# A change to a kernel

A Trainium2 kernel in raw Bass. Each change is traced through the code before it is run; then its result is given, and at the end why.

## The inputs

From the reference program:

~~~python
D_MODEL = 1024
BATCH = 1
SEQ = 1024
DEPTH = 2
DEC_BATCH = 8
DEC_SEQ = 4
PAST_LEN = 8192
PAGE_SIZE = 128
N_EVEN = (DEPTH + 1) // 2
N_ODD = DEPTH // 2
MLA_HEADS = 8
MLA_NOPE = 64
MLA_ROPE = 32
MLA_V = 64
MLA_Q_LORA = 384
MLA_KV_LORA = 256
MLA_WIDTH = MLA_HEADS * MLA_V
MLA_SCALE = (MLA_NOPE + MLA_ROPE) ** -0.5
ROPE_THETA = 10000.0
S5_GROUPS = 32
S5_GROUP_CH = 16
S5_STATE = 64
S5_WIDTH = S5_GROUPS * S5_GROUP_CH
NSA_HEADS = 16
NSA_KV_GROUPS = 2
NSA_REP = NSA_HEADS // NSA_KV_GROUPS
NSA_HEAD_DIM = 64
NSA_WIDTH = NSA_HEADS * NSA_HEAD_DIM
NSA_KV_WIDTH = NSA_KV_GROUPS * NSA_HEAD_DIM
NSA_BLOCK = 64
NSA_TOPK = 16
NSA_WINDOW = 512
NSA_QCHUNK = 64
NSA_SCALE = NSA_HEAD_DIM ** -0.5
FORCED_BONUS = float(NSA_REP + 1)
Q_BLOCK = 128
EPS = 1e-6
EVEN_SIZES = (MLA_Q_LORA, MLA_KV_LORA, MLA_ROPE, MLA_WIDTH, S5_WIDTH, S5_WIDTH)
EVEN_IN = sum(EVEN_SIZES)
ODD_SIZES = (NSA_WIDTH,) + (NSA_KV_WIDTH,) * 6 + (3 * NSA_HEADS, NSA_WIDTH)
ODD_IN = sum(ODD_SIZES)
~~~

The reference program's inputs, by name, type and shape:

~~~text
x_prompt: float32 [1, 1024, 1024]
x_sample: float32 [8, 4, 1024]
cache_mla: float32 [1, 640, 128, 288]
state_s5: float32 [1, 8, 32, 64, 2]
cache_nsa_kv: float32 [1, 640, 128, 4, 2, 64]
state_nsa_win: float32 [1, 8, 512, 2, 2, 64]
page_table: int32 [8, 64]
norm_even: float32 [1, 1024]
w_in_even: float32 [1, 1024, 2208]
mla_g_q: float32 [1, 384]
mla_g_kv: float32 [1, 256]
mla_w_uq: float32 [1, 384, 8, 96]
mla_w_uk: float32 [1, 256, 8, 64]
mla_w_uv: float32 [1, 256, 8, 64]
s5_lambda_re: float32 [1, 32, 64]
s5_lambda_im: float32 [1, 32, 64]
s5_log_dt: float32 [1, 32]
s5_b_re: float32 [1, 32, 64, 16]
s5_b_im: float32 [1, 32, 64, 16]
s5_c_re: float32 [1, 32, 16, 64]
s5_c_im: float32 [1, 32, 16, 64]
s5_d: float32 [1, 32, 16]
s5_w_glu: float32 [1, 512, 512]
s5_b_glu: float32 [1, 512]
w_out_even: float32 [1, 1024, 1024]
norm_odd: float32 [1, 1024]
w_in_odd: float32 [1, 1024, 2864]
nsa_pe_k: float32 [1, 64, 64]
nsa_pe_v: float32 [1, 64, 64]
nsa_phi1_k: float32 [1, 4096, 64]
nsa_phi2_k: float32 [1, 64, 64]
nsa_phi1_v: float32 [1, 4096, 64]
nsa_phi2_v: float32 [1, 64, 64]
w_out_odd: float32 [1, 1024, 1024]
norm_final: float32 [1024]
~~~

## The kernel

This version passes the check below. Parts that the changes do not touch are left out, as marked.

~~~python
from contextlib import ExitStack
import numpy as np
import concourse.bass as bass
import concourse.mybir as mybir
F32 = mybir.dt.float32
I32 = mybir.dt.int32
ALU = mybir.AluOpType
ACT = mybir.ActivationFunctionType
AX = mybir.AxisListType.X
ds = bass.ds
P = 128
D_MODEL, SEQ, DB, DT = 1024, 1024, 8, 4
NS = DB * DT
NTOK = SEQ + NS
NTILE = SEQ // P
# ... lines 16 to 92 left out
        S = {n: cleared(nc, ctx, "ev_s_" + n) for n in names}
# ... lines 94 to 162 left out
                    link = Chain(dve, S["dv"])
                    dve.wait_ge(S["ss"], 1)
                    nc.vector.tensor_scalar(st[:n, 1:2], st[:n, 0:1], 1.0 / D_MODEL, EPS, ALU.mult, ALU.add).then_inc(S["ms"], 1)
                    dve.wait_ge(S["sd"], 1)
                    nc.vector.reciprocal(st[:n, 3:4], st[:n, 2:3]).then_inc(S["rs"], 1)
                    dve.wait_ge(S["rs"], 1)
                    nc.vector.tensor_scalar(h[:n], x[:n], st[:n, 3:4], None, ALU.mult).then_inc(S["rs"], 1)
                    dve.wait_ge(S["T"], 1)
                    for b in range(2):
                        nc.vector.tensor_tensor(hT[:, 4 * b:4 * b + 4, :n], bank[:, b, :4 * n].rearrange("p (k t) -> p k t", k=4),
                                                g[:, 4 * b:4 * b + 4].unsqueeze(2).broadcast_to((P, 4, n)), ALU.mult).then_inc(S["hT"], 1)
                    dve.wait_ge(S["tok"], 1)
                    nc.vector.tensor_copy(low[:n, 0:512], bank[:n, 2, :]).then_inc(S["low"], 1)
                    nc.vector.tensor_copy(low[:n, 512:LOW], bank[:n, 3, 0:LOW - 512]).then_inc(S["low"], 1)
                    dve.wait_ge(S["ss2"], 2)
                    link(nc.vector.tensor_scalar(st[:n, 6:7], st[:n, 4:5], 1.0 / QL, EPS, ALU.mult, ALU.add))
                    nc.vector.tensor_scalar(st[:n, 7:8], st[:n, 5:6], 1.0 / KVL, EPS, ALU.mult, ALU.add).then_inc(S["ms"], 1)
                    dve.wait_ge(S["low"], 2)
                    hr = ROPE // 2
                    x1, x2 = low[:n, QL + KVL:QL + KVL + hr], low[:n, QL + KVL + hr:LOW]
                    nc.vector.tensor_tensor(rt[:n, 0], x1, trig[:n, 0], ALU.mult)
                    nc.vector.tensor_tensor(rt[:n, 1], x2, trig[:n, 1], ALU.mult)
                    nc.vector.tensor_tensor(rt[:n, 2], x1, trig[:n, 1], ALU.mult)
                    link(nc.vector.tensor_tensor(rt[:n, 3], x2, trig[:n, 0], ALU.mult))
                    nc.vector.tensor_tensor(rows[:n, KVL:KVL + hr], rt[:n, 0], rt[:n, 1], ALU.subtract)
                    link(nc.vector.tensor_tensor(rows[:n, KVL + hr:ROW], rt[:n, 2], rt[:n, 3], ALU.add))
                    dve.wait_ge(S["sd"], 2)
                    link(nc.vector.reciprocal(st[:n, 6:8], st[:n, 4:6]))
                    nc.vector.tensor_scalar(cqn[:n], low[:n, 0:QL], st[:n, 6:7], None, ALU.mult).then_inc(S["cqn"], 1)
                    nc.vector.scalar_tensor_tensor(out=rows[:n, 0:KVL], in0=low[:n, QL:QL + KVL], scalar=st[:n, 7:8],
                                                   in1=gkv[:n], op0=ALU.mult, op1=ALU.mult).then_inc(S["rows"], 1)
                    dve.wait_ge(S["fm"], 2)
                    for e in range(4):
                        src = bank[:, 5, e * n:(e + 1) * n]
                        if prompt:
                            nc.vector.tensor_copy(uS[:, e, :].rearrange("p (j k) -> p j k", j=CH), src.rearrange("p (k j) -> p j k", j=CH)).then_inc(S["u"], 1)
                        else:
                            nc.vector.tensor_copy(uS[:, e, :n].rearrange("p (t b) -> p t b", t=DT), src.rearrange("p (b t) -> p t b", t=DT)).then_inc(S["u"], 1)
                    dve.wait_ge(S["T2"], 1)
                    nc.vector.tensor_tensor(cqT[:, :, ds(tok0, n)], bank[:, 7, :3 * n].rearrange("p (k t) -> p k t", k=3),
                                            gq[:].unsqueeze(2).broadcast_to((P, 3, n)), ALU.mult)
                    nc.vector.tensor_copy(ckvT[:, :, ds(tok0, n)], bank[:, 0, :2 * n].rearrange("p (k t) -> p k t", k=2))
                    link(nc.vector.tensor_copy(krT[NOPE:QD, ds(tok0, n)], bank[NOPE:QD, 0, 2 * n:3 * n]))
        with nc.Fori(0, NTILE) as i:
            tile(P, i * P, True, i)
            next_iteration(nc, S.values())
        tile(NS, SEQ, False, None)
def attention(nc, c, block, S, buf, units, qT, kdim):
    bank = c["bank"]
    p, pT, nmax, den, rden = (buf[k] for k in ("p", "pT", "nmax", "den", "rden"))
    n = len(units)
    side = buf.get("side", {})
    def width(u):
        return units[u]["nblk"] * P
    def scores_ps(u):
        return bank[:, 2 * (u % 2):2 * (u % 2) + 2, :].rearrange("p a b -> p (a b)")
    pT_ps = bank[:, 4:6, :].rearrange("p a b -> p (a b)")
    def o_ps(u):
        return bank[:, 6, (u % 2) * HD:(u % 2 + 1) * HD]
    @block.tensor
    def _(pe):
        def scores(u):
            unit = units[u]
            if buf["qk_ready"]:
                pe.wait_ge(S["qk"], buf["qk_ready"])
            if u >= 2:
                pe.wait_ge(S["exp"], u - 1)
            w = width(u)
            for lo in range(0, w, 512):
                hi = min(w, lo + 512)
                t = nc.tensor.matmul(scores_ps(u)[:, lo:hi], qT[:kdim, unit["q0"]:unit["q0"] + P], unit["kT"][:, lo:hi], start=True, stop=True)
            t.then_inc(S["sc"], 1)
        def values(u):
            unit = units[u]
            pe.wait_ge(S["exp"], u + 1)
            if u >= 1:
                pe.wait_ge(S["pT"], u)
            for b in range(unit["nblk"]):
                t = nc.tensor.transpose(pT_ps[:, b * P:(b + 1) * P], p[:, u % 2, b * P:(b + 1) * P], c["ident"][:])
            t.then_inc(S["tr"], 1)
# ... lines 243 to 250 stand in the diff
            t.then_inc(S["pv"], 1)
        buf["pe_before"](pe)
        scores(0)
        for u in range(n):
            if ("pe", u) in side:
                side["pe", u](pe)
            if u + 1 < n:
                scores(u + 1)
            values(u)
            if u >= 1:
                weighted(u - 1)
        weighted(n - 1)
    @block.scalar
    def _(act):
        for u in range(n):
            act.wait_ge(S["mx"], u + 1)
            if u >= 2:
                act.wait_ge(S["tr"], u - 1)
                act.wait_ge(S["rd"], u - 1)
            nc.scalar.activation(p[:, u % 2, :width(u)], scores_ps(u)[:, :width(u)], ACT.Exp, bias=nmax[:, u % 2:u % 2 + 1],
                                 accum_out=den[:, u % 2:u % 2 + 1]).then_inc(S["exp"], 1)
            if ("act", u) in side:
                side["act", u](act)
    @block.vector
    def _(dve):
        link = Chain(dve, S["dv"])
        def maximum(u):
            dve.wait_ge(S["sc"], u + 1)
            for lo, m in units[u]["masks"]:
                link(nc.vector.tensor_tensor(scores_ps(u)[:, lo:lo + P], scores_ps(u)[:, lo:lo + P], m, ALU.add))
# ... lines 281 to 286 stand in the diff
                dve.wait_ge(S["pv"], u - 1)
            nc.vector.tensor_copy(pT[:, u % 2, :width(u)], pT_ps[:, :width(u)]).then_inc(S["pT"], 1)
        def out(u):
            dve.wait_ge(S["pv"], u + 1)
            dve.wait_ge(S["rd"], u + 1)
            units[u]["finish"](o_ps(u), rden[:, u % 2:u % 2 + 1], link).then_inc(S["o"], 1)
        buf["dve_before"](dve, link)
        maximum(0)
        for u in range(n):
            if ("dve", u) in side:
# ... lines 297 to 305 stand in the diff
def mla_prompt(nc, a, d, c, act_t):
    cqT, ckvT, krT, oa, qlat, qrope = (act_t[k] for k in ("cqT", "ckvT", "krT", "oa", "qlat", "qrope"))
    bank = c["bank"]
    with ExitStack() as ctx:
        ctx.callback(nc.all_engine_barrier)
        def sb(name, shape):
            return ctx.enter_context(nc.sbuf_tensor(name, shape, F32))
        cosT = sb("mp_cos", [P, NTOK])
        sinT = sb("mp_sin", [P, NTOK])
        rt = sb("mp_rt", [P, 2, 512])
        wq = sb("mp_wq", [P, 3, QD + ROPE])
        wk = sb("mp_wk", [P, 2, NOPE])
        wkT = sb("mp_wkT", [NOPE, 2, P])
        wv = sb("mp_wv", [P, 2, MV])
        qT = sb("mp_qT", [P, NTOK])
        v = sb("mp_v", [P, NTILE, MV])
        buf = {"p": sb("mp_p", [P, 2, SEQ]), "pT": sb("mp_pT", [P, 2, SEQ]), "nmax": sb("mp_nmax", [P, 2]),
               "den": sb("mp_den", [P, 2]), "rden": sb("mp_rden", [P, 2])}
        S = {n: cleared(nc, ctx, "mp_s_" + n) for n in ["tab", "w", "pre", "ev"] + ATT_SEMS}
        half = ROPE // 2
        with nc.Block() as block:
            @block.sync
            def _(sp):
                sp.dma_start(cosT[NOPE:QD], a["c_rope_cosT"]).then_inc(S["tab"], 16)
                sp.dma_start(sinT[NOPE:QD], a["c_rope_sinT"]).then_inc(S["tab"], 16)
                sp.wait_ge(S["tab"], 32)
        with nc.Fori(0, MH) as h:
            with nc.Block() as block:
                @block.sync
                def _(sp):
                    uq = a["mla_w_uq"][0].rearrange("(k p) h e -> p k h e", p=P)
                    sp.dma_start(wq[:, :, 0:QD], uq[:, :, ds(h, 1), :].rearrange("p k h e -> p k (h e)")).then_inc(S["w"], 16)
                    for lo, src in ((QD, NOPE + half), (QD + half, NOPE)):
                        sp.dma_start(wq[:, :, lo:lo + half], uq[:, :, ds(h, 1), src:src + half].rearrange("p k h e -> p k (h e)")).then_inc(S["w"], 16)
                    for dst, src in ((wk, a["mla_w_uk"]), (wv, a["mla_w_uv"])):
                        sp.dma_start(dst[:], src[0].rearrange("(k p) h e -> p k h e", p=P)[:, :, ds(h, 1), :].rearrange("p k h e -> p k (h e)")).then_inc(S["w"], 16)
                parts = ((0, 512), (512, 512), (SEQ, NS))
                def pe_before(pe):
                    pe.wait_ge(S["w"], 80)
                    for j, (t0, n) in enumerate(parts):
                        for k in range(3):
                            nc.tensor.matmul(bank[:QD, 2 * j, :n], wq[:, k, 0:QD], cqT[:, k, t0:t0 + n], start=k == 0, stop=k == 2)
                        for k in range(3):
                            t = nc.tensor.matmul(bank[NOPE:QD, 2 * j + 1, :n], wq[:, k, QD:QD + ROPE], cqT[:, k, t0:t0 + n], start=k == 0, stop=k == 2)
                        t.then_inc(S["pre"], 1)
                    for i in range(NTILE):
                        for k in range(2):
                            t = nc.tensor.matmul(bank[:, 6, i * MV:(i + 1) * MV], ckvT[:, k, i * P:(i + 1) * P], wv[:, k, :], start=k == 0, stop=k == 1)
                    for k in range(2):
                        t = nc.tensor.transpose(bank[:NOPE, 7, k * P:(k + 1) * P], wk[:, k, :], c["ident"][:])
                    t.then_inc(S["pre"], 1)
                    pe.wait_ge(S["ev"], 2)
                    for j in range(2):
                        for k in range(2):
                            t = nc.tensor.matmul(bank[:NOPE, 2 * j, :], wk[:, k, :], ckvT[:, k, j * 512:(j + 1) * 512], start=k == 0, stop=k == 1)
                        t.then_inc(S["pre"], 1)
                    pe.wait_ge(S["ev"], 5)
                    for k in range(2):
                        t = nc.tensor.matmul(bank[:, 4, k * NS:(k + 1) * NS], wkT[:, k, :], qT[:NOPE, SEQ:NTOK], start=True, stop=True)
                    t.then_inc(S["pre"], 1)
                def dve_before(dve, link):
                    for j, (t0, n) in enumerate(parts):
                        dve.wait_ge(S["pre"], j + 1)
                        nc.vector.tensor_scalar(qT[:NOPE, t0:t0 + n], bank[:NOPE, 2 * j, :n], MLA_SCALE, None, ALU.mult)
                        nc.vector.scalar_tensor_tensor(out=rt[NOPE:QD, 0, :n], in0=bank[NOPE:QD, 2 * j, :n], scalar=MLA_SCALE,
                                                       in1=cosT[NOPE:QD, t0:t0 + n], op0=ALU.mult, op1=ALU.mult)
                        link(nc.vector.scalar_tensor_tensor(out=rt[NOPE:QD, 1, :n], in0=bank[NOPE:QD, 2 * j + 1, :n], scalar=MLA_SCALE,
                                                            in1=sinT[NOPE:QD, t0:t0 + n], op0=ALU.mult, op1=ALU.mult))
                        nc.vector.tensor_tensor(qT[NOPE:QD, t0:t0 + n], rt[NOPE:QD, 0, :n], rt[NOPE:QD, 1, :n], ALU.add).then_inc(S["ev"], 1)
                        dve.wait_ge(S["ev"], j + 1)
                    dve.wait_ge(S["pre"], 4)
                    nc.vector.tensor_copy(v[:].rearrange("p i e -> p (i e)"), bank[:, 6, :]).then_inc(S["ev"], 1)
                    nc.vector.tensor_copy(wkT[:].rearrange("p k e -> p (k e)"), bank[:NOPE, 7, 0:2 * P]).then_inc(S["ev"], 1)
                    for j in range(2):
                        dve.wait_ge(S["pre"], 5 + j)
                        nc.vector.tensor_copy(krT[:NOPE, j * 512:(j + 1) * 512], bank[:NOPE, 2 * j, :]).then_inc(S["qk"], 1)
                    dve.wait_ge(S["pre"], 7)
                    link(nc.vector.tensor_copy(qlat[:, :, ds(h, 1), :].rearrange("p k h t -> p k (h t)"), bank[:, 4, 0:2 * NS].rearrange("p (k t) -> p k t", k=2)))
                    nc.vector.tensor_copy(qrope[NOPE:QD, ds(h, 1), :].rearrange("p h t -> p (h t)"), qT[NOPE:QD, SEQ:NTOK]).then_inc(S["qk"], 1)
                def finish(i):
# ... lines 386 to 424 left out
        S = {n: cleared(nc, ctx, "ms_s_" + n) for n in names}
# ... lines 426 to 787 left out
        S = {n: cleared(nc, ctx, "sp_s_" + n) for n in names}
# ... lines 789 to 890 left out
        S = {n: cleared(nc, ctx, "ss_s_" + n) for n in names}
# ... lines 892 to 971 left out
        S = {n: cleared(nc, ctx, "eo_s_" + n) for n in names}
# ... lines 973 to 1076 left out
        S = {n: cleared(nc, ctx, "op_s_" + n) for n in names}
# ... lines 1078 to 1204 left out
        S = {n: cleared(nc, ctx, "cm_s_" + n) for n in names}
# ... lines 1206 to 1330 left out
def nsa_prompt(nc, a, d, c, o):
    kv, ksT, kwT, gate, kcp, vcp, oall = (o[k] for k in ("kv", "ksT", "kwT", "gate", "kcp", "vcp", "oall"))
    bank = c["bank"]
    NC = 2 * NTILE
    with ExitStack() as ctx:
        ctx.callback(nc.all_engine_barrier)
        def sb(name, shape):
            return ctx.enter_context(nc.sbuf_tensor(name, shape, F32))
        qT = sb("np_q", [P, SEQ])
        gh = sb("np_gh", [P, 3, NTILE])
        cmask = sb("np_cmask", [P, NTILE, NC])
        sc = sb("np_sc", [P, NTILE, NC])
        cm = sb("np_cm", [P, 3, NTILE])
        pcT = sb("np_pcT", [P, SEQ])
        coef = sb("np_coef", [P, 2])
        buf = {"p": sb("np_p", [P, 2, SEQ]), "pT": sb("np_pT", [P, 2, SEQ]), "nmax": sb("np_nmax", [P, 2]),
               "den": sb("np_den", [P, 2]), "rden": sb("np_rden", [P, 2])}
        s_tab = cleared(nc, ctx, "np_s_tab")
        s_zero = cleared(nc, ctx, "np_s_zero")
        S = {n: cleared(nc, ctx, "np_s_" + n) for n in ["q", "cs", "cx", "ce", "cp", "ct", "ctt", "cv"] + ATT_SEMS}
        with nc.Block() as block:
            @block.sync
            def _(sp):
                sp.dma_start(cmask[:], a["c_cmask"]).then_inc(s_tab, 16)
                sp.wait_ge(s_zero, 2)
                for gg in range(NG):
                    sp.dma_start(kcp[HD:HD + 1, gg, :], a["c_cpos"]).then_inc(s_tab, 16)
                sp.wait_ge(s_tab, 48)
            @block.vector
            def _(dve):
                nc.vector.memset(qT[HD:HQ], 0.0).then_inc(s_zero, 1)
                nc.vector.memset(kcp[HD:HQ], 0.0).then_inc(s_zero, 1)
                nc.vector.memset(pcT[:], 0.0).then_inc(s_zero, 1)
                dve.wait_ge(s_zero, 3)
        for gg in range(NG):
            with nc.Fori(gg * NR, (gg + 1) * NR) as h:
                with nc.Block() as block:
                    @block.sync
                    def _(sp):
                        sp.dma_start(qT[:HD, :], d["qT"][ds(h * HD, HD), 0:SEQ]).then_inc(S["q"], 16)
                        sp.dma_start(qT[HD:HD + 1, :], a["c_slope"][ds(h, 1), :]).then_inc(S["q"], 16)
                    def pe_before(pe):
                        pe.wait_ge(S["q"], 32)
                        for i in range(NTILE):
                            t = nc.tensor.matmul(bank[:, 7, i * NC:(i + 1) * NC], qT[:HQ, i * P:(i + 1) * P], kcp[:HQ, gg, :], start=True, stop=True)
                        t.then_inc(S["cs"], 1)
                    def dve_before(dve, link):
                        link(nc.vector.tensor_copy(gh[:], gate[:, 0:NTILE, :].rearrange("p i (b h) -> p b i h", b=3)[:, :, :, ds(h, 1)].rearrange("p b i h -> p b (i h)")))
                    def cmp_max(dve, link):
                        V = nc.vector
                        dve.wait_ge(S["cs"], 1)
                        link(V.tensor_tensor(sc[:], bank[:, 7, 0:NTILE * NC].rearrange("p (i n) -> p i n", i=NTILE), cmask[:], ALU.add))
                        link(V.tensor_reduce(cm[:, 0], sc[:], AX, ALU.max))
                        link(V.tensor_scalar(cm[:, 0], cm[:, 0], -1e20, None, ALU.max))
                        V.tensor_tensor(sc[:], sc[:], cm[:, 0].unsqueeze(2).broadcast_to((P, NTILE, NC)), ALU.subtract).then_inc(S["cx"], 1)
                    def cmp_exp(act):
                        act.wait_ge(S["cx"], 1)
                        nc.scalar.activation(sc[:], sc[:], ACT.Exp).then_inc(S["ce"], 1)
                    def cmp_norm(dve, link):
                        V = nc.vector
                        dve.wait_ge(S["ce"], 1)
                        link(V.tensor_reduce(cm[:, 1], sc[:], AX, ALU.add))
                        link(V.tensor_scalar(cm[:, 1], cm[:, 1], 1e-30, None, ALU.max))
                        link(V.reciprocal(cm[:, 2], cm[:, 1]))
                        link(V.tensor_tensor(cm[:, 2], cm[:, 2], gh[:, 0], ALU.mult))
                        V.tensor_tensor(sc[:], sc[:], cm[:, 2].unsqueeze(2).broadcast_to((P, NTILE, NC)), ALU.mult).then_inc(S["cp"], 1)
                    def cmp_turn(half):
                        def f(pe):
                            pe.wait_ge(S["cp"], 1)
                            if half:
                                pe.wait_ge(S["ctt"], 1)
                            for i in range(4):
                                t = nc.tensor.transpose(bank[:NC, 7, i * P:(i + 1) * P], sc[:, 4 * half + i, :], c["ident"][:])
                            t.then_inc(S["ct"], 1)
                        return f
                    def cmp_turned(half):
                        def f(dve, link):
                            dve.wait_ge(S["ct"], half + 1)
                            nc.vector.tensor_copy(pcT[:NC, half * 512:(half + 1) * 512], bank[:NC, 7, :]).then_inc(S["ctt"], 1)
                        return f
                    def cmp_values(pe):
                        pe.wait_ge(S["ctt"], 2)
                        for i in range(NTILE):
                            for lo in range(0, P, HD):
                                t = nc.tensor.matmul(bank[lo:lo + HD, 7, i * HD:(i + 1) * HD], pcT[:, i * P + lo:i * P + lo + HD], vcp[:, gg * HD:(gg + 1) * HD], start=True, stop=True)
# ... lines 1416 to 1426 stand in the diff
                            dst = oall[:, i, ds(h * HD, HD)]
                            if branch == 1:
                                return nc.vector.tensor_scalar(dst, o_ps, coef[:, 0:1], None, ALU.mult)
                            return nc.vector.scalar_tensor_tensor(out=dst, in0=o_ps, scalar=coef[:, 0:1], in1=dst, op0=ALU.mult, op1=ALU.add)
                        return f
                    units = []
                    for i in range(NTILE):
                        units.append({"q0": i * P, "nblk": i + 1, "kT": ksT[:HQ, gg, :], "masks": [(i * P, c["causal"][:])], "finish": finish(i, 1),
                                      "v": lambda b: kv[:, b, 3 * KVW + gg * HD:3 * KVW + (gg + 1) * HD]})
                    for i in range(NTILE):
                        b0 = max(0, i - WIN // P)
                        masks = [((i - b0) * P, c["causal"][:])] + ([(0, c["winlow"][:])] if i >= WIN // P else [])
                        units.append({"q0": i * P, "nblk": i - b0 + 1, "kT": kwT[:HQ, gg, b0 * P:], "masks": masks, "finish": finish(i, 2),
                                      "v": lambda b, b0=b0: kv[:, b0 + b, 5 * KVW + gg * HD:5 * KVW + (gg + 1) * HD]})
                    buf.update(pe_before=pe_before, dve_before=dve_before, qk_ready=0, side=side)
                    attention(nc, c, block, S, buf, units, qT, HQ)
                next_iteration(nc, S.values())
def nsa_sample(nc, a, d, c, o):
    kTs, kcT, vc = (o[k] for k in ("kTs", "kcT", "vc"))
    bank = c["bank"]
    NQ = NH * DT
    GP = 4
    NG4 = NPAGE // GP
    SEL = NBLK + 1
    with ExitStack() as ctx:
        ctx.callback(nc.all_engine_barrier)
        def sb(name, shape):
            return ctx.enter_context(nc.sbuf_tensor(name, shape, F32))
        qall = sb("ns_qall", [P, NR, NS])
        q = sb("ns_q", [P, NQ])
        pg = sb("ns_pg", [P, NPAGE, 2 * KVW])
        kT = sb("ns_kT", [P, 2, 512])
        s = sb("ns_s", [NQ, PAST])
        sn = sb("ns_sn", [NQ, 2, DT])
        pT = sb("ns_pT", [P, 2, 512])
        pnT = sb("ns_pnT", [DT, 2, NQ])
        vnew = sb("ns_vnew", [DT, 2, KVW])
        calibi = sb("ns_calibi", [NQ, NBLK])
        bonus = sb("ns_bonus", [NQ, SEL])
        balibi = sb("ns_balibi", [NQ, SEL])
        kalibi = sb("ns_kalibi", [NQ, BLK])
        nalibi = sb("ns_nalibi", [NQ, DT])
        walibi = sb("ns_walibi", [NQ, WIN])
        same = sb("ns_same", [NQ, NQ])
        pc = sb("ns_pc", [NQ, NBLK])
        pcT = sb("ns_pcT", [NPAGE, 2, NQ])
        vcb = sb("ns_vcb", [NPAGE, 2, KVW])
        score = sb("ns_score", [NQ, SEL])
        left = sb("ns_left", [NQ, 2, SEL])
        top = sb("ns_top", [NQ, 2, 8])
        selb = sb("ns_selb", [NQ, SEL])
        st = sb("ns_st", [NQ, 8])
        gmax = sb("ns_gmax", [NQ, NG4 + 1])
        gden = sb("ns_gden", [NQ, NG4 + 1])
        win = sb("ns_win", [P, WIN // P, 2 * KVW])
        sw = sb("ns_sw", [NQ, WIN])
        wden = sb("ns_wden", [NQ, 2])
        wmax = sb("ns_wmax", [NQ, 3])
        wT = sb("ns_wT", [P, WIN // P * NQ])
        kwin = sb("ns_kwin", [P, WIN])
        ob = sb("ns_ob", [NQ, 3, HD])
        s_w = cleared(nc, ctx, "ns_s_w")
        s_zero = cleared(nc, ctx, "ns_s_zero")
        names = ["q", "new", "cs", "cx", "ce", "pc", "pcT", "imp", "sel", "co", "tr", "kT", "sc", "s", "mx", "exp", "pt", "pT", "pv", "ob", "st", "dv",
                 "wt", "wk", "ws", "wx", "we", "wp", "wpT", "wo", "nk", "ep"]
        S = {n: cleared(nc, ctx, "ns_s_" + n) for n in names}
        s_group = [cleared(nc, ctx, f"ns_s_group{i}") for i in range(NG4)]
        def load_group(eng, b, gi):
            pages = [eng.value_load(c["pages"][0:1, ds(b * NPAGE + GP * gi + j, 1)], min_val=0, max_val=POOL - 1) for j in range(GP)]
            for j, page in enumerate(pages):
                eng.dma_start(pg[:, GP * gi + j, :], a["cache_nsa_kv"][0, ds(page, 1)].rearrange("a p k g d -> (a p) (k g d)")[:, 2 * KVW:4 * KVW]).then_inc(s_group[gi], 16)
        def load_rest(eng, b):
            for gi in range(NG4 // 2, NG4):
                load_group(eng, b, gi)
        def load_next(eng, b, queue):
            nxt = eng.snap((b + 1) % DB)
            for gi in range(queue, NG4 // 2, 2):
                eng.wait_ge(S["pv"], gi + 1)
                eng.sem_clear(s_group[gi])
                load_group(eng, nxt, gi)
# ... lines 1507 to 1705 left out
    gate, oall = o["gate"], o["oall"]
# ... lines 1707 to 1723 left out
        S = {n: cleared(nc, ctx, "oo_s_" + n) for n in names}
# ... lines 1725 to 1842 left out
                o["oall"] = odd.enter_context(nc.sbuf_tensor("oall", [P, NTILE, NW], F32, side="right"))
# ... lines 1844 to 1907 left out
~~~

## The check

Each version is built for the chip and then run in the instruction-level simulator with its race detector on. The run must end, and the outputs must be finite and agree with the reference within bounds. A version can fail by a data race, a semaphore race, a deadlock, NaN or inf, wrong values, a read of memory that it has not written, or a refusal by the build. The simulator fills memory that was never written with NaN and refuses most reads of bytes that still belong to an earlier tile. The race detector takes semaphore waits and drains, with what follows from them, as order. Queue order serves between TensorE's matmuls and transposes, except in the row-tile case below; on another engine it does not order a compute instruction's write after an earlier compute instruction's read, whatever the distance. It also counts as data races, when nothing orders them, two engines on one PSUM bank and 32-partition quadrant, reads included; two matmuls from different row tiles of one tiling mode into one bank and quadrant; and two Pool instructions in which different Q7 cores both read or both write the same 16 partitions, the cores being counted from each operand's start partition. A wait on an engine's compute instruction covers its earlier compute instructions. Most reads of SBUF or PSUM bytes last written under another tensor's name are refused, padding included.

## Change 1, to the kernel above

~~~diff
--- before.py
+++ after.py
@@ -243,8 +243,8 @@
         def weighted(u):
             unit = units[u]
             pe.wait_ge(S["pT"], u + 1)
-            if u >= 2:
-                pe.wait_ge(S["o"], u - 1)
+            if u >= 1:
+                pe.wait_ge(S["o"], u)
             for lo in range(0, P, HD):
                 for b in range(unit["nblk"]):
                     t = nc.tensor.matmul(o_ps(u)[lo:lo + HD], pT[:, u % 2, b * P + lo:b * P + lo + HD], unit["v"](b), start=b == 0, stop=b == unit["nblk"] - 1)
@@ -281,6 +281,8 @@
             nc.vector.tensor_reduce(nmax[:, u % 2:u % 2 + 1], scores_ps(u)[:, :width(u)], AX, ALU.max, negate=True).then_inc(S["mx"], 1)
         def turned(u):
             dve.wait_ge(S["exp"], u + 1)
+            if u >= 2:
+                dve.wait_ge(S["o"], u - 1)
             nc.vector.reciprocal(rden[:, u % 2:u % 2 + 1], den[:, u % 2:u % 2 + 1]).then_inc(S["rd"], 1)
             dve.wait_ge(S["tr"], u + 1)
             if u >= 2:
@@ -297,9 +299,9 @@
                 side["dve", u](dve, link)
             if u + 1 < n:
                 maximum(u + 1)
+            turned(u)
             if u >= 1:
                 out(u - 1)
-            turned(u)
         out(n - 1)
         dve.wait_ge(S["o"], n)
 ATT_SEMS = ["qk", "sc", "mx", "exp", "tr", "rd", "pT", "pv", "o", "dv"]
@@ -1416,11 +1418,11 @@
                         t.then_inc(S["cv"], 1)
                     def cmp_add(dve, link):
                         dve.wait_ge(S["cv"], 1)
-                        dve.wait_ge(S["o"], NTILE)
+                        dve.wait_ge(S["o"], NTILE + 1)
                         dst = oall[:, :, ds(h * HD, HD)]
                         link(nc.vector.tensor_tensor(dst, bank[:, 7, :].rearrange("p (i x) -> p i x", i=NTILE), dst, ALU.add))
                     side = {("dve", 0): cmp_max, ("act", 0): cmp_exp, ("dve", 1): cmp_norm, ("pe", 2): cmp_turn(0), ("dve", 3): cmp_turned(0),
-                            ("pe", 4): cmp_turn(1), ("dve", 5): cmp_turned(1), ("pe", 6): cmp_values, ("dve", NTILE + 1): cmp_add}
+                            ("pe", 4): cmp_turn(1), ("dve", 5): cmp_turned(1), ("pe", 6): cmp_values, ("dve", NTILE + 2): cmp_add}
                     def finish(i, branch):
                         def f(o_ps, r, link):
                             link(nc.vector.tensor_tensor(coef[:, 0:1], r, gh[:, branch, i:i + 1], ALU.mult))
~~~

### Trace

1. Hunks in order.
 - `weighted`: the `o` wait goes from `u - 1` (for u>=2) to `u` (for u>=1), ahead of the bank 6 matmuls.
 - `turned`: adds a DVE wait `o >= u - 1` ahead of the `rden` write.
 - DVE loop: `turned(u)` now precedes `out(u-1)`.
 - `cmp_add`: wait `NTILE` becomes `NTILE + 1`, and its slot moves from ("dve", 9) to ("dve", 10), touching bank 7, `oall` and `o`.

2. Bank 6: can a matmul meet a DVE read? `o_ps(u)` alternates 64-column halves of one bank, so distinct columns do not help: the Trainium skill's PSUM page says that two engines on one bank and quadrant collide whatever the address. weighted(1) waits `o >= 1`, which is out(0)'s last instruction, the reader of `o_ps(0)`. weighted(2) waits `o >= 2`. weighted(15) waits `o >= 15`, so out(14) is done. In the other direction out(u) waits `pv >= u + 1`. Writes and reads alternate strictly on bank 6. Under the old count the order rested on `pT`, whose place in the queue has moved; the higher count takes over that duty.

3. Does the stronger wait close a cycle? DVE trip u is max(u+1), turned(u), out(u-1); PE trip u is scores(u+1), values(u), weighted(u-1).
 - Trip 0: values(0) needs `exp >= 1`; turned(0) needs `tr >= 1`; no out.
 - Trip 1: values(1) needs `pT >= 1` from turned(0). weighted(0) needs `pT >= 1` and no `o`. turned(1) needs `tr >= 2`, then out(0) needs `pv >= 1`.
 - Trip 2: weighted(1) needs `pT >= 2` and `o >= 1`, both from DVE trip 1. turned(2) needs `o >= 1`, `tr >= 3`, `pv >= 1`; out(1) needs `pv >= 2`.
 - Trip 15: weighted(14) needs `o >= 14`, from out(13) in DVE trip 14. turned(15) needs `o >= 14` and `pv >= 14`; out(14) follows.
 - Tail: weighted(15) needs `o >= 15` from out(14); out(15) needs `pv >= 16`.
 Every wait points to an earlier event. The MLA call follows the same pattern with its own n.

4. `rden`: turned(u) writes slot u%2, last read through `r` in out(u-2). DVE order does not cover write-after-read under this check. `dve.wait_ge(S["o"], u - 1)` covers exactly out(u-2): u=2 waits out(0), u=15 waits out(13). The reader out(u-1) waits `rd >= u`, its own reciprocal; reciprocal(u), possibly also complete, touches the other slot.

5. `coef[:, 0:1]` has a single slot: does out(u-1)'s write follow out(u-2)'s read? Formerly `rd >= u` implied it, since turned(u-1) sat after out(u-2). That path is gone. Now out(u-1) waits `pv >= u`, and weighted(u-1) waited `o >= u - 1`, which is out(u-2). For the tail, out(15) waits `pv >= 16`, following weighted(15)'s `o >= 15`. Ordered through PE.

6. `pT` and `pT_ps`: turned(u) still waits `pv >= u - 1` before reusing the pT slot, and values(u) still waits `pT >= u` before rewriting banks 4-5. ACT waits `rd >= u - 1` and `tr >= u - 1` before reusing `den` and `p`. Score banks still go through `exp`.

7. `cmp_add` at trip 10: trips 1 to 9 issued out(0) to out(8), so `o` reaches 9, equal to `NTILE + 1`. out(8) is finish(0, 2), which updates tile 0 of the same `dst`; the wait includes it. Waiting for 9 cannot stall, because its increment is already queued ahead. The add then accumulates, so taking tile 0's window term first only changes rounding order. `link` precedes out(9). `cv` comes at PE trip 6, and bank 7 has no later PE write printed in this head.

8. Side hooks across the reorder: PE trip 4 needs `ctt >= 1` from DVE trip 3's side; that follows DVE trip 2, whose needs end at PE trip 2. PE trip 6 needs `ctt >= 2` from DVE trip 5, which needs PE trip 4's `ct`. No loop forms.

9. MLA's finish body is left out, so it decides nothing here. Its bank 6 use for `v` is evacuated at `ev` 4, and PE waits `ev >= 5` before attention starts. `o` counts are raised only by out on DVE in both callers as printed, and successive outs are chained through `pv`, so no count is ambiguous.

10. No fault was found. The riskiest access is the bank 6 matmul beside out's read, closed by `pe.wait_ge(S["o"], u)`, which also orders `coef`. The forecast is a pass.

Verdict before the run: it passes the check (chance of passing: 92 in 100).

### Result

The version passed the check.

## Why change 1 passed

A near version failed with a data race:

~~~text
RaceCondition: Single-core race (core 0)
READ(oall) without proper synchronization with prior op WRITE(oall) which is DVE instruction #1856, but this READ is only synchronized with DVE instructions through #1855.
[cut]
~~~

From that version to this one:

~~~diff
--- before.py
+++ after.py
@@ -1419,5 +1419,5 @@
                     def cmp_add(dve, link):
                         dve.wait_ge(S["cv"], 1)
-                        dve.wait_ge(S["o"], NTILE)
+                        dve.wait_ge(S["o"], NTILE + 1)
                         dst = oall[:, :, ds(h * HD, HD)]
                         link(nc.vector.tensor_tensor(dst, bank[:, 7, :].rearrange("p (i x) -> p i x", i=NTILE), dst, ALU.add))
~~~

The most breakable place is `cmp_add`, which reads and rewrites all eight tiles of `dst = oall[:, :, ds(h * HD, HD)]`. Its slot moves to `("dve", NTILE + 2)`, trip 10. By then trips 1 to 9 have issued out(0) to out(8). out(8) is unit 8, `finish(0, 2)`, whose `scalar_tensor_tensor` writes tile 0 of the same columns. `dve.wait_ge(S["o"], NTILE + 1)` waits for nine increments, so it covers that write.

The near version keeps the slot but waits for `NTILE`, 8, which reaches only out(7). Its message names a READ of `oall` against the DVE WRITE #1856, synchronized only through #1855. The pair is likely `cmp_add`'s read and out(8)'s write, with #1855 the `coef` multiply that `link` had already waited for. Before the change, trip 9 followed out(0) to out(7), so 8 was exact.

The deciding rule is that on the Vector engine a read after a write needs a semaphore wait that covers the write, or an explicit drain.

The other risk, bank 6, is closed by `pe.wait_ge(S["o"], u)`: each weighted(u) follows out(u-1)'s read. No run of a version without that line is shown.

On a chip. No chip run of this version is shown, and a pass in the simulator leaves that open.

The trace in hindsight. The forecast was right. Step 7 decided the place that the near run exposes: trips 1 to 9 issue out(0) to out(8), `o` reaches 9, and out(8) updates tile 0. Steps 2, 4 and 5 closed bank 6, `rden` and `coef`; recounted, their values hold, u=15 and the tail included. For `coef`, `dve.wait_ge(S["o"], u - 1)` in `turned` also orders out(u-1) after out(u-2) for u of 2 and more, beside the path through PE. Step 3's line that the MLA call "follows the same pattern with its own n" and step 9 rest partly on left-out lines, since MLA's `finish` and units are not printed. The pass settles that doubt for the simulator.

To carry over. When a side step moves to a later trip of a loop, recount which earlier units the queue has issued by then, and check that its semaphore wait covers the last one that writes the bytes it reads, on the same Vector queue too.
